# Output-accumulator (z) tiles moved from one rotating pool per phase to single-slot pools with an explicit reuse order, plus the phase-boundary order of the operand split and one copy's engine

A Trainium2 kernel in Tile, reviewed for correctness before it was run.

## The reference

~~~python
import math
import jax
import jax.numpy as jnp
from jax import lax
import numpy as np
D_MODEL = 1024
BATCH = 1
SEQ = 4096
DEPTH = 1
DEC_BATCH = 8
DEC_SEQ = 8
PAST_LEN = 4096
PAGE_SIZE = 128
HEAD_DIM = 64
ATTN_HEADS = D_MODEL // 128
KV_HEADS = max(1, ATTN_HEADS // 4)
Q_PER_KV = ATTN_HEADS // KV_HEADS
ATTN_DIM = ATTN_HEADS * HEAD_DIM
KV_DIM = KV_HEADS * HEAD_DIM
WINDOW = 128
ATTN_BLOCK = WINDOW
MEM_HEADS = 4
MEM_DIM = MEM_HEADS * HEAD_DIM
N_MEM = 256
CONV_DIM = D_MODEL - ATTN_DIM - MEM_DIM
CONV_W = 3
CONV_BUF = CONV_W - 1
MIX_DIM = CONV_DIM + ATTN_DIM + MEM_DIM
IN_DIM = 4 * CONV_DIM + 2 * ATTN_DIM + 2 * KV_DIM + 2 * MEM_DIM
RMS_EPS = 1e-6
kernel_name = "hymba_conv_swa_sink_memxattn_step"
def _rmsnorm(x, g):
    xf = x.astype(jnp.float32)
    r = lax.rsqrt(jnp.mean(xf * xf, axis=-1, keepdims=True) + RMS_EPS)
    return (xf * r).astype(x.dtype) * g
def _split_cols(z):
    sizes = (CONV_DIM, CONV_DIM, CONV_DIM, CONV_DIM,
             ATTN_DIM, KV_DIM, KV_DIM, ATTN_DIM, MEM_DIM, MEM_DIM)
    idx, acc = [], 0
    for s in sizes[:-1]:
        acc += s
        idx.append(acc)
    return jnp.split(z, idx, axis=-1)
def _sink_attend(q, k, v, sink, mask):
    s = jnp.einsum('...qkgd,...skd->...kgqs', q, k).astype(jnp.float32) * (HEAD_DIM ** -0.5)
    s = jnp.where(mask, s, -jnp.inf)
    sk = sink.astype(jnp.float32)[:, :, None]
    m = jnp.maximum(jnp.max(s, axis=-1), sk)
    p = jnp.exp(s - m[..., None])
    p = p / (jnp.sum(p, axis=-1) + jnp.exp(sk - m))[..., None]
    return jnp.einsum('...kgqs,...skd->...qkgd', p.astype(v.dtype), v)
def _window_prompt(q, k, v, sink):
    b, s = q.shape[0], q.shape[1]
    nb = s // ATTN_BLOCK
    qb = q.reshape(b, nb, ATTN_BLOCK, KV_HEADS, Q_PER_KV, HEAD_DIM)
    kb = k.reshape(b, nb, ATTN_BLOCK, KV_HEADS, HEAD_DIM)
    vb = v.reshape(b, nb, ATTN_BLOCK, KV_HEADS, HEAD_DIM)
    kk = jnp.concatenate([jnp.concatenate([jnp.zeros_like(kb[:, :1]), kb[:, :-1]], axis=1), kb], axis=2)
    vv = jnp.concatenate([jnp.concatenate([jnp.zeros_like(vb[:, :1]), vb[:, :-1]], axis=1), vb], axis=2)
    a = jnp.arange(ATTN_BLOCK)[:, None]
    j = jnp.arange(2 * ATTN_BLOCK)[None, :]
    diff = a + ATTN_BLOCK - j
    blk = jnp.arange(nb)[:, None, None]
    valid_key = (blk * ATTN_BLOCK + j[None] - ATTN_BLOCK) >= 0
    mask = (diff >= 0)[None] & (diff < WINDOW)[None] & valid_key
    o = _sink_attend(qb, kk, vv, sink, mask[None, :, None, None])
    return o.reshape(b, s, ATTN_DIM)
def _window_sample(q, k, v, buf_k, buf_v, sink):
    n, t = q.shape[0], q.shape[1]
    kk = jnp.concatenate([buf_k, k], axis=1)
    vv = jnp.concatenate([buf_v, v], axis=1)
    i = jnp.arange(t)[:, None]
    j = jnp.arange(WINDOW + t)[None, :]
    diff = i + WINDOW - j
    mask = (diff >= 0) & (diff < WINDOW)
    o = _sink_attend(q, kk, vv, sink, mask)
    return o.reshape(n, t, ATTN_DIM), kk[:, -WINDOW:], vv[:, -WINDOW:]
def _mem_attend(q, mk, mv):
    s = jnp.einsum('nthd,nmhd->nhtm', q, mk).astype(jnp.float32) * (HEAD_DIM ** -0.5)
    p = jax.nn.softmax(s, axis=-1)
    o = jnp.einsum('nhtm,nmhd->nthd', p.astype(mv.dtype), mv)
    return o.reshape(q.shape[0], q.shape[1], MEM_DIM)
def _layer(x, conv_buf, buf_k, buf_v, mem_k, mem_v, g_pre, g_post, w_in, conv_w, sink, w_out, prompt):
    n, t = x.shape[0], x.shape[1]
    h = _rmsnorm(x, g_pre)
    z = h @ w_in
    cb, cc, ch, cg, q, k, v, ag, mq, mg = _split_cols(z)
    u = cc * ch
    up = jnp.concatenate([conv_buf, u], axis=1)
    conv = conv_w[0] * up[:, 0:t] + conv_w[1] * up[:, 1:t + 1] + conv_w[2] * up[:, 2:t + 2]
    out_a = jax.nn.silu(cg) * cb * conv
    new_conv = up[:, -CONV_BUF:]
    q = q.reshape(n, t, KV_HEADS, Q_PER_KV, HEAD_DIM)
    k = k.reshape(n, t, KV_HEADS, HEAD_DIM)
    v = v.reshape(n, t, KV_HEADS, HEAD_DIM)
    sink_g = sink.reshape(KV_HEADS, Q_PER_KV)
    if prompt:
        o_b = _window_prompt(q, k, v, sink_g)
        new_k, new_v = k[:, -WINDOW:], v[:, -WINDOW:]
    else:
        o_b, new_k, new_v = _window_sample(q, k, v, buf_k, buf_v, sink_g)
    out_b = jax.nn.silu(ag) * o_b
    o_c = _mem_attend(mq.reshape(n, t, MEM_HEADS, HEAD_DIM), mem_k, mem_v)
    out_c = jax.nn.silu(mg) * o_c
    y = jnp.concatenate([out_a, out_b, out_c], axis=-1) @ w_out
    return x + _rmsnorm(y, g_post), new_conv, new_k, new_v
def setup_inputs(seed: int = 0) -> dict:
    key = jax.random.key(seed)
    ks = jax.random.split(key, 20)
    f32 = jnp.float32
    nrm = lambda k, shp, sc: jax.random.normal(k, shp, f32) * sc
    return {
        "x_prompt": nrm(ks[0], (BATCH, SEQ, D_MODEL), 1.0),
        "x_sample": nrm(ks[1], (DEC_BATCH, DEC_SEQ, D_MODEL), 1.0),
        "mem_prompt": nrm(ks[2], (BATCH, N_MEM, D_MODEL), 1.0),
        "cache_win_k": nrm(ks[3], (DEPTH, DEC_BATCH, WINDOW, KV_HEADS, HEAD_DIM), 1.0),
        "cache_win_v": nrm(ks[4], (DEPTH, DEC_BATCH, WINDOW, KV_HEADS, HEAD_DIM), 1.0),
        "state_conv": nrm(ks[5], (DEPTH, DEC_BATCH, CONV_BUF, CONV_DIM), 1.0),
        "cache_mem_k": nrm(ks[6], (DEPTH, DEC_BATCH, N_MEM, MEM_HEADS, HEAD_DIM), 1.0),
        "cache_mem_v": nrm(ks[7], (DEPTH, DEC_BATCH, N_MEM, MEM_HEADS, HEAD_DIM), 1.0),
        "norm_pre": 1.0 + nrm(ks[8], (DEPTH, D_MODEL), 0.05),
        "norm_post": 1.0 + nrm(ks[9], (DEPTH, D_MODEL), 0.05),
        "norm_mem": 1.0 + nrm(ks[10], (DEPTH, D_MODEL), 0.05),
        "w_in": nrm(ks[11], (DEPTH, D_MODEL, IN_DIM), D_MODEL ** -0.5),
        "conv_w": nrm(ks[12], (DEPTH, CONV_W, CONV_DIM), CONV_W ** -0.5),
        "attn_sinks": nrm(ks[13], (DEPTH, ATTN_HEADS), 0.5),
        "w_mem_kv": nrm(ks[14], (DEPTH, D_MODEL, 2 * MEM_DIM), D_MODEL ** -0.5),
        "w_out": nrm(ks[15], (DEPTH, MIX_DIM, D_MODEL), MIX_DIM ** -0.5),
    }
def reference(x_prompt, x_sample, mem_prompt, cache_win_k, cache_win_v, state_conv,
              cache_mem_k, cache_mem_v, norm_pre, norm_post, norm_mem, w_in, conv_w,
              attn_sinks, w_mem_kv, w_out):
    xp, xs = x_prompt, x_sample
    bp, m = mem_prompt.shape[0], mem_prompt.shape[1]
    wkp, wvp, cvp, mkp, mvp, wks, wvs, cvs = [], [], [], [], [], [], [], []
    for l in range(DEPTH):
        mkv = _rmsnorm(mem_prompt, norm_mem[l]) @ w_mem_kv[l]
        mk = mkv[..., :MEM_DIM].reshape(bp, m, MEM_HEADS, HEAD_DIM)
        mv = mkv[..., MEM_DIM:].reshape(bp, m, MEM_HEADS, HEAD_DIM)
        zero_buf = jnp.zeros((xp.shape[0], CONV_BUF, CONV_DIM), xp.dtype)
        xp, cb_p, k_p, v_p = _layer(xp, zero_buf, None, None, mk, mv, norm_pre[l], norm_post[l],
                                    w_in[l], conv_w[l], attn_sinks[l], w_out[l], True)
        xs, cb_s, k_s, v_s = _layer(xs, state_conv[l], cache_win_k[l], cache_win_v[l],
                                    cache_mem_k[l], cache_mem_v[l], norm_pre[l], norm_post[l],
                                    w_in[l], conv_w[l], attn_sinks[l], w_out[l], False)
        wkp.append(k_p); wvp.append(v_p); cvp.append(cb_p); mkp.append(mk); mvp.append(mv)
        wks.append(k_s); wvs.append(v_s); cvs.append(cb_s)
    return (xp, xs, jnp.stack(wkp), jnp.stack(wvp), jnp.stack(cvp), jnp.stack(mkp), jnp.stack(mvp),
            jnp.stack(wks), jnp.stack(wvs), jnp.stack(cvs))
_drawn_inputs = setup_inputs
def setup_inputs(seed=0):
    import zlib
    import numpy as np
    out = dict(_drawn_inputs(seed))
    spreads = {}
    factors = {'attn_sinks': 8.0}
    for name, (base, spread) in spreads.items():
        noise = np.random.default_rng([zlib.crc32(name.encode()), seed]).standard_normal(out[name].shape)
        drawn = base * np.exp(spread * noise) if base else spread * noise
        out[name] = jnp.asarray(drawn.astype(out[name].dtype))
    for name, factor in factors.items():
        out[name] = (out[name] * factor).astype(out[name].dtype)
    return out
~~~

## The kernel before

This version passed the check below.

Parts that the change does not touch are left out, as marked.

~~~python
from contextlib import ExitStack
import concourse.bass as bass
import concourse.tile as tile
from concourse import mybir
from concourse.masks import make_identity
from concourse._compat import with_exitstack
F32 = mybir.dt.float32
F32R = mybir.dt.float32r
U8 = mybir.dt.uint8
AF = mybir.ActivationFunctionType
ALU = mybir.AluOpType
AX = mybir.AxisListType
P = 128
D = 1024
KT = D // P
KH = KT // 2
HD = 64
NS = 64
NB = 8
NT = 4096 + NS
HW = 260
NBLK = NT // (2 * HW)
CT = 256
NCH = 4096 // CT
EPS = 1e-6
SCALE = 0.125
NEG = -3.0e38
PRODUCTS = (("A11", "B11"), ("A12", "B21"), ("S2", "T2"), ("S3", "T3"), ("S1", "T1"), ("S4", "B22"), ("A22", "T4"))
NP_ = len(PRODUCTS)
PHASES = (((8, 9), (14, 15), (16, 17), (12, 13)), ((0, 1), (2, 3), (4, 5), (6, 7)), ((10, 11), (18, 19), (20, 21)))
PLAIN_BLOCKS = 2
# ... lines 32 to 34 left out
def hybrid_layer(ctx: ExitStack, tc: tile.TileContext, a: dict):
    nc = tc.nc
    TE, V, S, G, DMA = nc.tensor, nc.vector, nc.scalar, nc.gpsimd, nc.sync
    const = ctx.enter_context(tc.tile_pool(name="const", bufs=1))
    tiny = ctx.enter_context(tc.tile_pool(name="tiny", bufs=3))
    gpre = const.tile([P, KT], F32, name="gpre")
    DMA.dma_start(gpre, a["gpre"])
    ident = const.tile([P, P], F32, name="ident")
    make_identity(nc, ident)
    ones = const.tile([P, P], F32, name="ones")
    G.memset(ones, 1.0)
    mhalf = const.tile([P, 8], F32, name="mhalf")
    G.memset(mhalf, -0.5)
    S.mul(tiny.tile([P, 8], F32, tag="mx", name="table"), mhalf, 1.0)
    gmem = const.tile([P, KT], F32, name="gmem")
    convw = const.tile([P, 2, 3], F32, name="convw")
    zs = const.tile([P, 14, NS], F32, name="zs")
    mix_s = const.tile([P, 8, NS], F32, name="mix_s")
# ... lines 53 to 55 left out
    sd = {}
    qd = tc.dram_tile([2, 7, P, NT], F32R, name="qd")
    vd = tc.dram_tile([P, NT], F32, name="vd")
    md = tc.dram_tile([KT, P, NT], F32, name="md")
    wa = ctx.enter_context(tc.tile_pool(name="wa", bufs=3 * NP_))
    pa = ExitStack()
    wb_stack = ExitStack()
    wb = wb_stack.enter_context(tc.tile_pool(name="wb", bufs=NP_, side="right"))
    psa = ExitStack()
    hxp = pa.enter_context(tc.tile_pool(name="hx", bufs=6))
    hp = pa.enter_context(tc.tile_pool(name="hp", bufs=2))
    own = ExitStack()
    def open_phase(ph):
        nonlocal tp, zp, natp, pa2, pa1
        if ph == 0:
            natp = own.enter_context(tc.tile_pool(name="nat", bufs=2))
            tp = own.enter_context(tc.tile_pool(name="t0", bufs=7))
        zp = own.enter_context(tc.tile_pool(name=f"z{ph}", bufs=(5, 7, 3)[ph]))
        if ph > 0:
            tp = own.enter_context(tc.tile_pool(name=f"t{ph}", bufs=(9, 4)[ph - 1]))
        if ph != 1:
            psa.close()
            pa2 = psa.enter_context(tc.tile_pool(name=f"pa{ph}", bufs=2, space=bass.MemoryType.PSUM))
            if ph == 2:
                pa1 = psa.enter_context(tc.tile_pool(name="pa1", bufs=1, space=bass.MemoryType.PSUM))
    tp = zp = natp = pa2 = pa1 = None
    def accumulator(i, w, name):
        if w == 2:
            return pa2.tile([P, 2, 512], F32, tag="xy"[i % 2], name=name, bufs=2 if pa1 is None else 1)
        return pa1.tile([P, 1, 512], F32, tag="xy"[i % 2], name=name)
    def z_tile(w, name):
        return zp.tile([P, w, 2, HW], F32, tag=f"z{w}", name=name)
    late = []
    def flush():
        for fn in late:
            fn()
        late.clear()
    store_queue = [G]
    def store(dst, src):
        if store_queue[0] is G:
            G.dma_start(dst, src)
        else:
            late.append(lambda: DMA.dma_start(dst, src))
    def temp(name):
        return tp.tile([P, 2 + 2 * HW], F32, tag="t", name=name)
    def w_slot(qi, name):
        return (wa if qi < 3 else wb).tile([P, 2, 512], F32R, tag="w", name=name)
    def w_raw(pair, o):
        return a["w_in"][pair[int(o[1]) - 1]][:, 512 * (int(o[2]) - 1) : 512 * int(o[2])]
    def w_split(w, raw):
        copy = S.copy(w[:, 0], raw)
        if store_queue[0] is DMA:
            tc.keep_in_program_order(copy)
        V.tensor_tensor(w[:, 1], raw, f(w[:, 0]), op=ALU.subtract)
    def w_load(ph, qi, o):
# ... lines 111 to 114 left out
    def w_sums(pair, step, keep):
        t = sums_of.setdefault(pair, {})
        if step == 0:
            for o in ("A21", "A22", "A11", "A12"):
                t[o] = temp(f"ws{pair[0]}{o}")[:, :512]
                DMA.dma_start(t[o], w_raw(pair, o))
        elif step == 1:
            s1 = temp(f"ws{pair[0]}S1")[:, :512]
            V.tensor_tensor(s1, t["A21"], t["A22"], op=ALU.add)
# ... lines 124 to 138 left out
    def x_load(b, o):
        kh, g0 = int(o[1]) - 1, (2 * b + int(o[2]) - 1) * HW
        t = hxp.tile([P, KH, HW], F32, tag="hx", name=f"xl{b}{o}")
# ... lines 142 to 148 left out
    RG = 104
# ... lines 150 to 152 left out
    def rows_load(b, again=False):
        rows[b] = (temp(f"rb{b}")[:, : 2 * HW] if again else natp.tile([P, 2 * HW], F32, tag="rb", name=f"rb{b}"))
        DMA.dma_start(rows[b], rowd[b].partition_broadcast(P))
    def row_load(j, queue=DMA):
        if j < 5 * NBLK:
            g = RG * j - NS
            if 2 <= j < 10 or 12 <= j < 14:
                t = (wa if j < 7 or j == 12 else wb).tile([P, 2, 512], F32, tag="w", name=f"nat{j}")
                t = nat[j] = t.rearrange("p a n -> p (a n)")
            else:
                t = nat[j] = natp.tile([P, D], F32, tag="nat", name=f"nat{j}")
# ... lines 164 to 168 left out
    def row_step():
# ... lines 170 to 173 left out
        if i == 0:
            nat["r"] = tiny.tile([P, 8], F32, tag="r", name=f"r{b}", bufs=2)
        r, t = nat["r"], nat.pop(j)
        S.activation(t[:RG], t[:RG], AF.Square, accum_out=r[:RG, i : i + 1])
        if j in (10, 11) or j >= 14:
            row_load(after_nat[0], S)
            after_nat[0] += 1
# ... lines 181 to 193 left out
    def rows_product():
        acc = pa2.tile([P, 2, 512], F32, tag="y", name="rows_y", bufs=2)[:, :, :HW]
        for half in range(2):
            TE.matmul(acc[:, half], ones[:RG], nat["diag"][:, HW * half : HW * half + HW], start=True, stop=True)
        rows[PLAIN_BLOCKS] = natp.tile([P, 2 * HW], F32, tag="rb", name="rb_first")
        S.copy(rows[PLAIN_BLOCKS].rearrange("p (a n) -> p a n", a=2), acc)
    def row_queue():
        for b in [b for b, n in row_spreads.items() if n == 1]:
# ... lines 202 to 212 left out
    def scale(x, b, o):
        rb = rows[b][:, HW * (int(o[2]) - 1) : HW * int(o[2])]
        V.tensor_tensor(x, x, rb.unsqueeze(1).to_broadcast([P, KH, HW]), op=ALU.mult)
        if b >= PLAIN_BLOCKS or o != "B12":
            store(hd[b][o], x)
    def t_sum(ph, b, o):
        ops = xs[ph, b]
        if o in ("T1", "T2"):
            ops[o] = hxp.tile([P, KH, HW], F32, tag="hx", name=f"x{ph}_{b}{o}")
# ... lines 222 to 228 left out
    def split(src, name):
        hi = hp.tile([P, KH, HW], F32R, tag="hi", name=f"hi{name}")
        lo = hp.tile([P, KH, HW], F32R, tag="lo", name=f"lo{name}")
        S.copy(hi, src)
        V.tensor_tensor(lo, src, f(hi), op=ALU.subtract)
        return hi, lo
# ... lines 235 to 241 left out
    def evict(p, banks, z1, z2):
# ... lines 243 to 245 left out
        if p == 0:
            S.copy(h(z2, 1), c)
        elif p == 1:
            add(h(z1, 0), h(z2, 1))
        elif p == 2:
            add(h(z1, 1), h(z2, 1))
        elif p == 3:
            add(h(z2, 0), h(z1, 1))
        elif p == 4:
            add(h(z2, 1), h(z2, 0))
            add(h(z1, 1), h(z1, 1))
        elif p == 5:
            add(h(z1, 1), h(z1, 1))
        else:
# ... lines 260 to 264 left out
    def finish_parts(b, z, idx, zsi):
        z = flat(z)
        if b == 0:
            S.copy(zs[:, zsi, :], z[:, :NS])
        if idx == 0 and b == NBLK - 1:
            kl = temp("kl")
            S.copy(kl[:, :P], z[:, 2 * HW - P :])
            store(a["o_kp"], kl[:, :P])
        hi = temp(f"zh{b}_{idx}")[:, : 2 * HW].bitcast(F32R)
        S.copy(hi, z)
        lo = (temp("kl_")[:, : 2 * HW] if idx == 0 else z).bitcast(F32R)
        V.tensor_tensor(lo, z, f(hi), op=ALU.subtract)
        store(f(qd[0, idx, :, tokens(b)]), f(hi))
        store(f(qd[1, idx, :, tokens(b)]), f(lo))
    def finish_v(b, z):
        t = temp(f"v{b}")[:, : 2 * HW]
        S.copy(t, flat(z))
        if b == 0:
            S.copy(zs[:, 5, :], t[:, :NS])
        if b == NBLK - 1:
            store(a["o_vp"], t[:, 2 * HW - P :])
# ... lines 286 to 294 left out
    ub_prev = [None, None]
    def finish_conv_gate(b, ct, zg):
        zg = flat(zg)
        th = temp(f"cth{b}_{ct}")[:, : 2 * HW]
        S.activation(th, zg, AF.Tanh, scale=0.5)
        V.scalar_tensor_tensor(zg, th, 1.0, zg, op0=ALU.add, op1=ALU.mult)
    def finish_conv(b, ct, zc, zh, zg, zb):
        zc, zh, zg, zb = (flat(z) for z in (zc, zh, zg, zb))
        n = 2 * HW
        ns = NS if b == 0 else 0
        m = n - ns
        V.scalar_tensor_tensor(zg, zb, 0.5, zg, op0=ALU.mult, op1=ALU.mult)
        ub = temp(f"ub{b}_{ct}")[:, : 2 + m]
        if ns:
            us = tiny.tile([P, NB, 10], F32, tag="us", name=f"us{ct}", bufs=2)
            tc.keep_in_program_order(DMA.dma_start(us[:, :, 0:2], a["convst"][ct]))
            V.memset(ub[:, 0:2], 0.0)
            V.tensor_tensor(us[:, :, 2:10], zc[:, :ns].rearrange("p (b t) -> p b t", b=NB),
                            zh[:, :ns].rearrange("p (b t) -> p b t", b=NB), op=ALU.mult)
            store(a["o_convs"][ct], us[:, :, 8:10])
        else:
            V.tensor_copy(ub[:, 0:2], ub_prev[ct])
        V.tensor_tensor(ub[:, 2:], zc[:, ns:], zh[:, ns:], op=ALU.mult)
        ub_prev[ct] = tiny.tile([P, 2], F32, tag=f"tail{ct}", name=f"tail{b}_{ct}", bufs=2)
        V.tensor_copy(ub_prev[ct], ub[:, m : m + 2])
        if b == NBLK - 1:
            store(a["o_convp"][ct], ub_prev[ct])
        acc = temp(f"cacc{b}_{ct}")[:, :n]
        parts = [(ub, acc[:, ns:n], m, None)]
        if ns:
            parts.append((us, acc[:, :ns].rearrange("p (b t) -> p b t", b=NB), 8, 1))
        for u, dst, w, batched in parts:
            for i in range(3):
                src = u[:, :, i : i + w] if batched else u[:, i : i + w]
                if i == 0:
                    V.tensor_scalar(dst, src, convw[:, ct, 0:1], None, op0=ALU.mult)
                else:
                    V.scalar_tensor_tensor(dst, src, convw[:, ct, i : i + 1], dst, op0=ALU.mult, op1=ALU.add)
        V.tensor_tensor(acc, acc, zg, op=ALU.mult)
        store(md[ct, :, tokens(b)], acc)
        if ns:
            S.copy(mix_s[:, ct, :], acc[:, :ns])
    def finish(ph, b, zz, second):
        jobs = []
        for qi, pair in enumerate(PHASES[ph]):
            z, ct = zz[qi // 2][second][:, qi % 2], pair[second]
            if ct < 8:
                if not second and qi % 2:
                    jobs.append(lambda z=z, c=ct // 4: finish_conv_gate(b, c, z))
                elif second and qi % 2:
                    z1, z2 = zz[qi // 2]
                    zq = z1[:, 0], z2[:, 0], z1[:, 1], z2[:, 1]
                    jobs.append(lambda zq=zq, c=ct // 4: finish_conv(b, c, *zq))
            elif ct == 13:
                jobs.append(lambda z=z: finish_v(b, z))
            elif ct in (8, 9, 14, 15, 16, 17):
                idx, zsi = (ct - 6, ct + 4) if ct < 12 else (ct - 10, ct - 8)
                jobs.append(lambda z=z, idx=idx, zsi=zsi: finish_gate(b, z, idx, zsi))
            else:
                idx, zsi = (0, 4) if ct == 12 else (ct - 9, ct) if ct < 12 else (ct - 15, ct - 18)
                jobs.append(lambda z=z, idx=idx, zsi=zsi: finish_parts(b, z, idx, zsi))
        return jobs
    ws = {}
    hs = {}
    xs = {}
    steps = [(ph, b, p) for ph in range(3) for b in range(0 if ph else PLAIN_BLOCKS, NBLK) for p in range(NP_)]
    open_phase(0)
    def h_load(i):
        if i < len(steps) and steps[i][0] == 2:
            ph, b, p = steps[i]
            o = PRODUCTS[p][1]
            t = hxp.tile([P, KH, HW], F32, tag="hx", name=f"x{ph}_{b}{o}")
            DMA.dma_start(t, hd[b][o])
            xs.setdefault((ph, b), {})[o] = t
    def h_split(i):
        if i < len(steps):
            ph, b, p = steps[i]
            o = PRODUCTS[p][1]
            hs[i] = split(xs[ph, b][o], f"{ph}_{b}{o}")
    def x_of(ph, b, o):
        if ph == 0 or b < PLAIN_BLOCKS:
            t = x_load(b, o)
        else:
            t = hxp.tile([P, KH, HW], F32, tag="hx", name=f"x{ph}_{b}{o}")
            DMA.dma_start(t, hd[b][o])
        xs.setdefault((ph, b), {})[o] = t
    def x_gain(ph, b, o):
        if ph == 0 or b < PLAIN_BLOCKS:
            gain(xs[ph, b][o], o)
    def x_scale(ph, b, o):
        if ph == 0 or b < PLAIN_BLOCKS:
            scale(xs[ph, b][o], b, o)
    def x_ready(ph, b, o):
# ... lines 388 to 411 left out
    PLAIN = (("A21", "B11", "x"), ("A11", "B11", "y"), ("A22", "B21", "x"), ("A12", "B21", "y"),
             ("A21", "B12", "x"), ("A11", "B12", "y"), ("A22", "B22", "x"), ("A12", "B22", "y"))
    raw0, zz, pending, h0, kept = {}, {}, {}, {}, {}
    def x_split(b, o, meanwhile=lambda: None):
        x = xs[0, b][o]
        h0[b, o] = hi, lo = [hp.tile([P, KH, HW], F32R, tag=n, name=f"{n}0_{b}{o}") for n in ("hi", "lo")]
# ... lines 418 to 423 left out
    def first_w(o, *qs):
        for q in qs or range(4):
            raw0[q, o] = w_load(0, q, o)
    def first_fill(o, q, raw=None):
        ws[0, q, o] = w_slot(q, f"w0_{q}{o}")
        w_split(ws[0, q, o], raw0.pop((q, o)) if raw is None else raw)
    def first_sums(q, k):
        def again(o):
# ... lines 432 to 453 left out
    def plain_jobs(b, s):
# ... lines 455 to 462 left out
        return {
# ... lines 464 to 477 left out
            (1, 6): lambda: [*gains(2, "B12"), *scales(2, "B21", "B12"), *row],
            (1, 7): lambda: [lambda: h_split(0), *gains(2, "B22"), *scales(2, "B22"), lambda: t_sum(0, 2, "T1"), *row,
                             *z_rows(1, 1)],
        }[b, s]()
# ... lines 482 to 494 left out
    def plain_block(b):
        banks, zz[b] = {}, [[None, None], [None, None]]
        for s, (wo_, ho, tag) in enumerate(PLAIN):
# ... lines 498 to 501 left out
            for q in range(4):
                if q % 2 == 0 and not adds:
                    banks[q // 2, tag] = accumulator("xy".index(tag), 2, f"c0_{b}_{q}_{s}")
                product(ws[0, q, wo_], h0[b, ho], banks[q // 2, tag][:, q % 2], not adds, adds)
                if adds and q % 2:
                    if half == 0:
                        zz[b][q // 2][row] = z_tile(2, f"z0_{b}_{q}_{row}")
                    S.copy(zz[b][q // 2][row][:, :, half], banks[q // 2, tag][:, :, :HW])
                upto = len(jobs) * (q + 1) // 4
                for fn in jobs[done:upto]:
                    fn()
                done = upto
    in_order = ExitStack()
    in_order.enter_context(tc.manual_schedule(engines={mybir.EngineType.PE, mybir.EngineType.DVE, mybir.EngineType.SP,
                                                       mybir.EngineType.Activation, mybir.EngineType.Pool}))
    x_of(0, 0, "B11")
    first_w("A21")
    first_w("A11", 0, 1)
    x_of(0, 0, "B21")
    idle = accumulator(1, 2, "idle")
    for _ in range(12):
        TE.matmul(idle[:, 0, :P], ones, ident, start=True, stop=True)
    x_split(0, "B11", lambda: first_fill("A21", 0))
    for q in range(4):
        if q > 0:
# ... lines 527 to 535 left out
    pending[3] = [lambda: first_sums(3, 1), lambda: first_fills(3, "S4")]
    right = ctx.enter_context(ExitStack())
    pre_stack, mem_stack = ExitStack(), ExitStack()
    mss = const.tile([P, 4], F32, name="mss")
    third = {}
    def third_start():
        keep = right.enter_context(tc.tile_pool(name="memkv", bufs=1, side="right"))
        third["mk"] = keep.tile([P, 2, 4, 256], F32R, name="mk")
        third["mkv"] = keep.tile([P, 2, 512], F32, name="mkv")
        sink, nsink = (keep.tile([P, 8], F32, name=n) for n in ("sink", "nsink"))
        third["sink"], third["nsink"] = sink, nsink
        wmask = third["wmask"] = keep.tile([P, 2, P], U8, name="wmask")
        negs = third["negs"] = keep.tile([P, 2, P], F32, name="negs")
# ... lines 549 to 553 left out
        third["pre"] = pre_stack.enter_context(tc.tile_pool(name="pre", bufs=1, side="right"))
        third["mem"] = mem_stack.enter_context(tc.tile_pool(name="mem", bufs=3, side="right"))
        third["ps"] = psa.enter_context(tc.tile_pool(name="psm", bufs=2, space=bass.MemoryType.PSUM))
        tc.keep_in_program_order(DMA.dma_start(gmem, a["gmem"]))
    def mem_load(k):
        xm = third["mem"].tile([P, 256], F32, tag="xm", name=f"xm{k}")
        DMA.dma_start(xm, a["memt"][:, k, :])
        wm = third["mem"].tile([P, 512], F32, tag="wm", name=f"wm{k}")
# ... lines 562 to 572 left out
    def mem_product(k):
        if k == 0:
            third["acc"] = [third["ps"].tile([P, 512], F32, tag="m", name=f"mem_acc{m}") for m in range(2)]
        xm, wm = third.pop(k)
        S.mul(xm, xm, gmem[:, k : k + 1])
        for m in range(2):
            TE.matmul(third["acc"][m], xm[:, m * P : (m + 1) * P], wm, start=k == 0, stop=k == KT - 1)
    def mem_out():
        for m in range(2):
            o = third["mkv"][:, m, :]
            V.tensor_scalar(o, third["acc"][m], mss[:, 2 * m : 2 * m + 1], None, op0=ALU.mult)
            store(a["o_memk"][m * P : (m + 1) * P, :], o[:, 0:256])
            store(a["o_memv"][m * P : (m + 1) * P, :], o[:, 256:512])
    def mem_keys():
        mk, mkv = third["mk"], third["mkv"]
        t = third["ps"].tile([P, 512], F32, tag="m", name="mkt").rearrange("p (j m k) -> p j m k", j=2, m=2)
# ... lines 589 to 591 left out
        for hh in range(2):
            src = t[hh * 64 : hh * 64 + 64].rearrange("p j m k -> p j (m k)")
            hi = mk[hh * 64 : hh * 64 + 64, 0, hh:4:2, :]
            for half in (hh, 1 - hh):
                r = slice(half * 64, half * 64 + 64)
                S.copy(mk[r, 0, hh:4:2, :], src)
                V.tensor_tensor(mk[r, 1, hh:4:2, :], src, f(hi), op=ALU.subtract)
    def third_jobs(b, p):
        n = NP_ * (b - 1) + p
        jobs = []
        if 0 <= n < KT:
# ... lines 603 to 626 left out
    def next_fill(nph, q, o):
        ws[nph, q, o] = w_slot(q, f"w{nph}_{q}{o}")
        w_split(ws[nph, q, o], raws.pop((q, o)))
    def next_loads(o, rows_place=False):
        jobs = []
        for h in range(2):
            def pair(h=h):
                t = natp.tile([P, D], F32, tag="nat", name=f"wn{h}{o}") if rows_place else None
# ... lines 635 to 645 left out
    def wo_split(j):
        k, h = divmod(j, 2)
        wo[k][h] = wa.tile([P, 2, 512], F32R, tag="w", name=f"wo{k}_{h}")
        w_split(wo[k][h], wo_raw.pop(j))
    last = NBLK - 1
    SWITCH = {(0, last - 1, 6): lambda: next_loads("A11", True),
              (0, last, 1): lambda: [*next_fills("A11"), *next_loads("A12"), *next_loads("S2", True)],
              (0, last, 3): lambda: [*next_fills("A12"), *next_fills("S2")],
              (1, 0, 0): lambda: next_loads("S3"),
              (1, 0, 1): lambda: next_loads("S1"),
              (1, 0, 2): lambda: [*next_fills("S3"), *next_loads("S4")],
              (1, 0, 3): lambda: [*next_fills("S1"), *next_loads("A22")],
              (1, 0, 4): lambda: next_fills("S4"),
              (1, 0, 5): lambda: next_fills("A22")}
    def input_projection():
        for i, (ph, b, p) in enumerate(steps):
            if ph > 0 and b == 0 and p == 0:
                for fn in pending.pop(i, ()):
                    fn()
                flush()
                in_order.close()
                store_queue[0] = DMA
                own.close()
                if ph == 2:
                    wb_stack.close()
                open_phase(ph)
                if ph == 2:
                    third_start()
            quads = range(len(PHASES[ph]))
            flush()
            h_load(i + 3)
            h_split(i + 1)
            jobs = list(pending.pop(i, ()))
            if ph < 2:
                jobs += next_block(ph, b, p)
            if ph == 2:
                jobs += third_jobs(b, p)
            if (ph, b) in sums_at and p in (2, 3, 4):
                jobs.append(lambda pair=sums_at[ph, b], k=p - 2: w_sums(pair, k, sums_to[pair]))
            if i > 0 and steps[i - 1][0] == 1 and steps[i - 1][1] == NBLK - 1:
                o = PRODUCTS[steps[i - 1][2]][0]
                for q in range(len(PHASES[2])):
                    jobs.append(lambda q=q, o=o: next_load(2, q, o))
                    pending.setdefault(i + 1, []).append(lambda q=q, o=o: next_fill(2, q, o))
# ... lines 690 to 698 left out
            for q in quads:
                w = min(2, len(quads) - q // 2 * 2)
                if q % 2 == 0:
                    if p < 2:
                        zz[b][q // 2][1 - p] = z_tile(w, f"z{ph}_{b}_{q}_{1 - p}")
                    acc = accumulator(i, w, f"c{ph}_{b}_{q}_{p}")
                product(ws[ph, q, PRODUCTS[p][0]], hs[i], acc[:, q % 2])
                if q % 2 == w - 1:
                    evict(p, acc, *zz[b][q // 2])
                upto = len(jobs) * (q + 1) // len(quads)
                for fn in jobs[done:upto]:
                    fn()
                done = upto
            if p >= 5:
                ends = finish(ph, b, zz[b], p - 5)
                now = 2 if ph == 0 and b < NBLK - 1 else len(ends)
                pending.setdefault(i + 1, []).extend(ends[:now])
                pending.setdefault(i + 2, []).extend(ends[now:])
        for i in sorted(pending):
            for fn in pending[i]:
                fn()
        flush()
    chunks = {}
    def open_attention():
        nonlocal ps, mixp, qp, pp
        own.close()
        mem_stack.close()
        psa.close()
        pa.close()
        ps = ctx.enter_context(tc.tile_pool(name="ps", bufs=1, space=bass.MemoryType.PSUM))
        mixp = ctx.enter_context(tc.tile_pool(name="mixp", bufs=2))
        qp = att.enter_context(tc.tile_pool(name="qp", bufs=2))
        pp = att.enter_context(tc.tile_pool(name="pp", bufs=2))
    ps = mixp = qp = pp = yp = None
    att = ctx.enter_context(ExitStack())
    def psum(tag, name):
        return ps.tile([P, 512], F32, tag=tag, name=name, bufs={"z": 3, "s": 2, "t": 2}.get(tag, 1))
    class Pipe:
# ... lines 737 to 741 left out
        def start(self):
# ... lines 743 to 750 left out
            if self.waiting:
                self.new = [self.waiting.pop(0)]
                next(self.new[0][0])
        def drain(self):
            while self.waiting or self.new or self.first or self.third:
                self.start()
    def both_values(o, left, right):
        n = len(left)
        for i in range(n):
            for half, steps in enumerate((left, right)):
# ... lines 761 to 763 left out
    class Chunk:
        def __init__(self, c):
            self.c = c
            self.t0 = NS + CT * c
            self.ts = slice(self.t0, self.t0 + CT)
        def load_keys(self):
            c, t0 = self.c, self.t0
            self.kst = (qp if c else third["pre"]).tile([P, 4, P + CT], F32R, tag="k", name=f"kst{c}")
            lo = P if c == 0 else 0
            if c == 0:
                G.memset(f(self.kst[:, :, 0:P]), 0.0)
            for kvh in range(2):
                for half in range(2):
                    G.dma_start(self.kst[half * 64 : half * 64 + 64, 2 * kvh : 2 * kvh + 2, lo:],
                                  qd[:, 0, kvh * 64 : kvh * 64 + 64, t0 - P + lo : t0 + CT].rearrange("a p n -> p a n"))
            self.vT = (qp if c else third["pre"]).tile([P, CT], F32, tag="vT", name=f"vT{c}")
            DMA.dma_start(self.vT, vd[:, self.ts])
        def load_queries(self):
            self.q = (qp if self.c else third["pre"]).tile([P, 12, CT], F32R, tag="q", name=f"q{self.c}")
# ... lines 783 to 787 left out
        def load_mix(self):
            self.mix = (yp if self.c % 3 == 2 else mixp).tile([P, KT, CT], F32, tag="mix", name=f"mix{self.c}", bufs=1 if self.c % 3 == 2 else 2)
            DMA.dma_start(self.mix, md[:, :, self.ts].rearrange("k p n -> p k n"))
        def values(self, vt_prev):
            self.vts = [vt_prev]
            for i in range(2):
                t = psum("t", f"vtp{self.c}_{i}")
                TE.transpose(t[:, 0:P], self.vT[:, i * P : i * P + P], ident)
                vt = qp.tile([P, P], F32, tag="v", name=f"vt{self.c}_{i}", bufs=5)
                S.copy(vt, t[:, 0:P])
                self.vts.append(vt)
        def pairs(self):
# ... lines 800 to 810 left out
        def cross_unit(self, h, pts):
            c, nb = self.c, CT // P
            q = self.q[:, h]
            p = pp.tile([P, nb, 256], F32, tag="p", name=f"xp{c}_{h}")
            mx, nm, den, rd = (tiny.tile([P, 4], F32, tag=n, name=f"x{n}{c}_{h}") for n in ("mx", "nm", "den", "rd"))
# ... lines 816 to 827 left out
            for kt in range(2):
# ... lines 829 to 831 left out
                pt = pp.tile([P, CT], F32, tag="xpt", name=f"xpt{c}_{h}_{kt}", bufs=6)
                (S.copy if kt else V.tensor_copy)(pt, t[:, :CT])
                pts.append(pt)
        def window_pair(self, i):
# ... lines 836 to 842 left out
        def window_unit(self, i, kvh, steps):
            b = 2 * self.c + i
            first = b == 0
            sm = pp.tile([P, 4, P], F32, tag="sm", name=f"sm{b}_{kvh}")
            for half in range(2):
                s = psum("s", f"ws{b}_{kvh}_{half}")
                s3 = s.rearrange("p (h k) -> p h k", h=2)
                for hh in range(2):
                    for part in range(2):
                        TE.matmul(s3[:, hh, :], self.q[:, 4 + 2 * (2 * half + hh) + kvh, i * P : i * P + P],
                                  self.kst[:, 2 * kvh + part, i * P : i * P + 2 * P], start=part == 0, stop=part == 1)
                S.copy(sm[:, 2 * half : 2 * half + 2, :], s3[:, :, P : 2 * P])
                V.copy_predicated(sm[:, 2 * half : 2 * half + 2, :], third["wmask"], third["negs"] if first else s3[:, :, 0:P])
            mx = tiny.tile([P, 4], F32, tag="mx", name=f"wmx{b}_{kvh}")
            V.tensor_reduce(mx, sm, axis=AX.X, op=ALU.max)
            nm = tiny.tile([P, 4], F32, tag="nm", name=f"wnm{b}_{kvh}")
            V.scalar_tensor_tensor(nm, mx, -SCALE, third["nsink"][:, 4 * kvh : 4 * kvh + 4], op0=ALU.mult, op1=ALU.min)
            es = tiny.tile([P, 4], F32, tag="es", name=f"wes{b}_{kvh}")
            V.tensor_tensor(es, nm, third["sink"][:, 4 * kvh : 4 * kvh + 4], op=ALU.add)
            S.activation(es, es, AF.Exp)
            den = tiny.tile([P, 4], F32, tag="den", name=f"wden{b}_{kvh}")
# ... lines 864 to 867 left out
            rd = tiny.tile([P, 4], F32, tag="rd", name=f"wrd{b}_{kvh}")
# ... lines 869 to 875 left out
            pt = pp.tile([P, 512], F32, tag="pt", name=f"wpt{b}_{kvh}", bufs=3)
            S.copy(pt, t)
            p3 = pt.rearrange("p (h q) -> p h q", h=4)
            if not first:
                pv = pp.tile([P, 512], F32, tag="pv", name=f"wpv{b}_{kvh}", bufs=3)
# ... lines 881 to 891 left out
    def transpose_to(dst, srcs, name):
        t = psum("t", name)
        off = 0
        for s_, r in srcs:
            TE.transpose(t[:r, off : off + P], s_, ident)
            off += P
        S.copy(dst, t[: srcs[0][1], :off])
    def sample_mem(sp, bh):
        nb = NB // 2
        km = sp.tile([P, 2, nb, 256], F32, tag="km", name=f"skm{bh}")
        vm = sp.tile([P, 2, nb, 256], F32, tag="vm", name=f"svm{bh}")
# ... lines 903 to 906 left out
        qb = sp.tile([P, 2, nb, 32], F32, tag="qb", name=f"sqm{bh}")
# ... lines 908 to 919 left out
        mx, nm, den, rd = (tiny.tile([P, 4], F32, tag=n, name=f"sm{n}{bh}") for n in ("mx", "nm", "den", "rd"))
        V.tensor_reduce(mx[:, 0:1], s, axis=AX.X, op=ALU.max)
        V.tensor_scalar(nm[:, 0:1], mx[:, 0:1], -SCALE, None, op0=ALU.mult)
        p = sp.tile([P, 256], F32, tag="p", name=f"smp{bh}")
# ... lines 924 to 927 left out
        pt = sp.tile([P, 2, P], F32, tag="pt", name=f"smpt{bh}")
# ... lines 929 to 936 left out
        on = sp.tile([P, 256], F32, tag="on", name=f"smon{bh}")
        S.copy(on, o)
        yield
        t = psum("t", f"smot{bh}")
# ... lines 941 to 943 left out
        for j in range(2):
            for hh in range(2):
                r = slice(hh * 64, hh * 64 + 64)
                c0 = (2 * j + hh) * 8
                V.scalar_tensor_tensor(mix_s[r, 2 + j, :].rearrange("p (b t) -> p b t", b=NB)[:, bs], t4[r, j, :, c0 : c0 + 8],
                                       0.5, zs[r, 12 + j, :].rearrange("p (b t) -> p b t", b=NB)[:, bs],
                                       op0=ALU.mult, op1=ALU.mult)
        yield
    def sample_window(sp):
        kc = sp.tile([P, NB, P], F32, name="skc")
        vc = sp.tile([P, NB, P], F32, name="svc")
        DMA.dma_start(kc, a["cwk"])
        DMA.dma_start(vc, a["cwv"])
        msk = sp.tile([P, 4, 192], U8, name="smask")
        neg = sp.tile([P, 4, 192], F32, name="sneg")
        DMA.dma_start(neg, a["smask"])
        scol = sp.tile([P, 2], F32, name="scol")
        DMA.dma_start(scol[:, 0:1], a["sinkcol"])
        qb = sp.tile([P, NB, 64], F32, name="sqw")
# ... lines 963 to 972 left out
        vn = sp.tile([64, P], F32, name="svn")
        transpose_to(vn, [(zs[:, 5, :], 64)], "svnt")
        sm = sp.tile([P, 4, 192], F32, name="ssm")
        for half in range(2):
            s = psum("s", f"sws{half}")
            s3 = s.rearrange("p (h k) -> p h k", h=2)
            for i in range(2):
# ... lines 980 to 983 left out
                TE.matmul(s3[:, i, P:192], qb[:, 2 * pr : 2 * pr + 2, :].rearrange("p b c -> p (b c)"), zs[:, 4, :],
                          start=True, stop=True)
            S.copy(sm[:, 2 * half : 2 * half + 2, :], s3[:, :, 0:192])
        V.copy_predicated(sm, msk, neg)
        mx = tiny.tile([P, 4], F32, tag="mx", name="swmx")
        V.tensor_reduce(mx, sm, axis=AX.X, op=ALU.max)
        nm = tiny.tile([P, 4], F32, tag="nm", name="swnm")
        V.tensor_scalar(nm, mx, -SCALE, scol[:, 1:2], op0=ALU.mult, op1=ALU.min)
        es = tiny.tile([P, 4], F32, tag="es", name="swes")
        S.activation(es, nm, AF.Exp, bias=scol[:, 0:1])
        den = tiny.tile([P, 4], F32, tag="den", name="swden")
# ... lines 995 to 997 left out
        rd = tiny.tile([P, 4], F32, tag="rd", name="swrd")
# ... lines 999 to 1002 left out
        pt = sp.tile([P, 4, P], F32, name="swpt")
        transpose_to(pt.rearrange("p a b -> p (a b)"), [(sm[:, i, 0:P], P) for i in range(4)], "swt0")
        ptn = sp.tile([64, 4, P], F32, name="swptn")
# ... lines 1006 to 1013 left out
        for j in range(4):
            for kvh in range(2):
                r = slice(kvh * 64, kvh * 64 + 64)
                c0 = (kvh * 4 + j) * 8
                V.scalar_tensor_tensor(mix_s[r, 4 + j, :].rearrange("p (b t) -> p b t", b=NB), o3[r, :, c0 : c0 + 8], 0.5,
                                       zs[r, 6 + j, :].rearrange("p (b t) -> p b t", b=NB), op0=ALU.mult, op1=ALU.mult)
        tc.keep_in_program_order(DMA.dma_start(a["o_kn"], zs[:, 4:6, :]))
# ... lines 1021 to 1028 left out
    for c in range(2):
# ... lines 1030 to 1032 left out
        for i in range(8 * c, 8 * c + 8):
            pipe.start()
            if i == 9:
                pre_stack.close()
                yp = ctx.enter_context(tc.tile_pool(name="yp", bufs=2, side="right"))
                chunk_load(2)
            if i == 13:
                chunks[2].load_mix()
    gpost = wa.tile([P, 2, 512], F32, tag="w", name="gpost").rearrange("p a n -> p (a n)")
    DMA.dma_start(gpost, a["gpost"].partition_broadcast(P))
    G.tensor_scalar(gpost, gpost, float(D) ** 0.5, None, op0=ALU.mult)
    class Block:
        def __init__(self, b):
            self.b, self.m = b, NS if b == 32 else P
        def load(self):
            b, m = self.b, self.m
            self.xr = yp.tile([P, D], F32, tag="xr", name=f"xr{b}")
            DMA.dma_start(self.xr[:m], a["x_s"] if b == 32 else a["x_p"][b * P : (b + 1) * P, :])
        def split(self):
            parts = lambda n: wa.tile([P, 2, 512], F32R, tag="w", name=n).rearrange("p a (b n) -> p (a b) n", n=P)
            b = self.b
            hi = parts(f"mh{b}")
            if b == 32:
                S.copy(hi[:, :, 0:NS], mix_s)
                V.tensor_tensor(hi[:, :, NS:P], mix_s, f(hi[:, :, 0:NS]), op=ALU.subtract)
                self.hl = [hi]
                return
            src = chunks[b // 2].mix[:, :, (b % 2) * P : (b % 2) * P + P]
            lo = parts(f"ml{b}")
            S.copy(hi, src)
            V.tensor_tensor(lo, src, f(hi), op=ALU.subtract)
            self.hl = [hi, lo]
        def run(self, last, start):
            b, m = self.b, self.m
            yn = yp.tile([P, D], F32, tag="yn", name=f"yn{b}", bufs=1)
            dst = a["o_ys"] if b == 32 else a["o_yp"][b * P : (b + 1) * P, :]
            st = tiny.tile([P, 4], F32, tag="ms", name=f"yst{b}")
            parts = [(0, 512), (512, 768), (768, D)] if last else [(0, 512), (512, D)]
            for p, (c0, c1) in enumerate(parts):
                acc = psum("z", f"y{b}_{p}")[:, : c1 - c0]
                j, passes = 0, 3 if m == P else 2
                for k in range(KT):
                    if k in (2, 6):
                        start()
                    for l, r in ((0, 0), (1, 0), (0, 1)) if m == P else ((0, 0), (0, 1)):
                        TE.matmul(acc, self.hl[l][:, k], wo[k][c0 // 512][:, r, c0 % 512 : c0 % 512 + c1 - c0], start=j == 0, stop=j == passes * KT - 1)
                        j += 1
                if m < P:
                    S.copy(yn[:m, c0:c1], acc[m : 2 * m])
                    V.tensor_tensor(acc[:m], acc[:m], yn[:m, c0:c1], op=ALU.add)
                end = last and p == 2
                if not end:
                    V.tensor_tensor(yn[:m, c0:c1], acc[:m], gpost[:m, c0:c1], op=ALU.mult)
                S.activation((psum("t", "sq") if end else acc)[:m, : c1 - c0], acc[:m], AF.Square, accum_out=st[:m, p : p + 1])
                if last and p == 1:
                    V.tensor_tensor(st[:m, 0:1], st[:m, 0:1], st[:m, 1:2], op=ALU.add)
            p = len(parts) - 1
            V.tensor_scalar(st[:m, 3:4], st[:m, 0:1], st[:m, p : p + 1], D * EPS, op0=ALU.add, op1=ALU.add)
            G.tensor_tensor(st[:m, 3:4], st[:m, 3:4], mhalf[:m, 0:1], op=ALU.pow)
            if last:
                V.tensor_tensor(yn[:m, 768:D], acc[:m], gpost[:m, 768:D], op=ALU.mult)
            for cs in (slice(0, 512), slice(512, D)) if last else (slice(0, D),):
                V.scalar_tensor_tensor(self.xr[:m, cs], yn[:m, cs], st[:m, 3:4], self.xr[:m, cs], op0=ALU.mult, op1=ALU.add)
# ... lines 1096 to 1125 left out
    sm = ctx.enter_context(tc.tile_pool(name="smem", bufs=1))
    sw = ctx.enter_context(tc.tile_pool(name="swin", bufs=1))
# ... lines 1128 to 1142 left out
_OUTS = {
# ... lines 1144 to 1147 left out
def _layout(np, i):
# ... lines 1149 to 1179 left out
    o["sinkcol"] = np.tile(np.repeat(i["attn_sinks"][0], 8), 2).reshape(128, 1)
# ... lines 1181 to 1199 left out
def kernel(**inputs):
# ... lines 1201 to 1208 left out
    for name, arr in lay.items():
        arrays[f"in_{name}"] = arr
        args[name] = nc.dram_tensor(f"in_{name}", arr.shape, _mybir.dt.from_np(arr.dtype), kind="ExternalInput").ap()
    for name, shape in _OUTS.items():
        args[name] = nc.dram_tensor(name, shape, _mybir.dt.float32, kind="ExternalOutput").ap()
# ... lines 1214 to 1235 left out
~~~

## The change

The change pins each z tile of the Strassen-style projection to a known address. `z_tile` pops single-slot pools from a list, and `z_done` returns them in the order in which the finishing jobs release them. Four pools outlive the phase 0 to 1 boundary, and the phase 2 pools that are popped first are laid over places that are already idle, so the next phase's first evictions need not wait for the last finishing work. At a phase boundary the operand split now comes before that finishing work, and one small `mix_s` copy moves from the Scalar engine to the Vector engine.

~~~diff
--- before.py
+++ after.py
@@ -64,28 +64,44 @@
     psa = ExitStack()
     hxp = pa.enter_context(tc.tile_pool(name="hx", bufs=6))
     hp = pa.enter_context(tc.tile_pool(name="hp", bufs=2))
     own = ExitStack()
+    kept_z = ExitStack()
+    zp, used = {}, {1: [], 2: []}
+    def z_pool(where, name, w=2):
+        return where.enter_context(tc.tile_pool(name=name, bufs=1))
     def open_phase(ph):
-        nonlocal tp, zp, natp, pa2, pa1
+        nonlocal tp, natp, pa2, pa1
         if ph == 0:
+            z = [z_pool(kept_z, f"z{n}") for n in range(4)]
             natp = own.enter_context(tc.tile_pool(name="nat", bufs=2))
-            tp = own.enter_context(tc.tile_pool(name="t0", bufs=7))
-        zp = own.enter_context(tc.tile_pool(name=f"z{ph}", bufs=(5, 7, 3)[ph]))
-        if ph > 0:
-            tp = own.enter_context(tc.tile_pool(name=f"t{ph}", bufs=(9, 4)[ph - 1]))
+            zp[2] = [*z, z_pool(own, "z4")]
+            kept_z.z4 = zp[2][-1]
+        elif ph == 1:
+            zp[2].remove(kept_z.z4)
+            zp[2][:0] = [z_pool(own, f"z{n}") for n in (5, 6, 7)]
+        else:
+            z = [z_pool(own, n) for n in ("z10", "z11", "y2", "y3", "z8", "z9", "y0", "y1")]
+            zp[2], zp[1] = [*z[4:6], *z[:2]], [*z[6:], *z[2:4]]
+        tp = own.enter_context(tc.tile_pool(name=f"t{ph}", bufs=(7, 9, 4)[ph]))
         if ph != 1:
             psa.close()
             pa2 = psa.enter_context(tc.tile_pool(name=f"pa{ph}", bufs=2, space=bass.MemoryType.PSUM))
             if ph == 2:
                 pa1 = psa.enter_context(tc.tile_pool(name="pa1", bufs=1, space=bass.MemoryType.PSUM))
-    tp = zp = natp = pa2 = pa1 = None
+    tp = natp = pa2 = pa1 = None
     def accumulator(i, w, name):
         if w == 2:
             return pa2.tile([P, 2, 512], F32, tag="xy"[i % 2], name=name, bufs=2 if pa1 is None else 1)
         return pa1.tile([P, 1, 512], F32, tag="xy"[i % 2], name=name)
     def z_tile(w, name):
-        return zp.tile([P, w, 2, HW], F32, tag=f"z{w}", name=name)
+        pool = zp[w].pop(0)
+        used[w].append(pool)
+        return pool.tile([P, w, 2, HW], F32, tag="z", name=name)
+    def z_done(order):
+        for w in zp:
+            zp[w] += [used[w][i] for i in order if i < len(used[w])]
+            used[w] = []
     late = []
     def flush():
         for fn in late:
             fn()
@@ -332,9 +348,9 @@
                     V.scalar_tensor_tensor(dst, src, convw[:, ct, i : i + 1], dst, op0=ALU.mult, op1=ALU.add)
         V.tensor_tensor(acc, acc, zg, op=ALU.mult)
         store(md[ct, :, tokens(b)], acc)
         if ns:
-            S.copy(mix_s[:, ct, :], acc[:, :ns])
+            V.tensor_copy(mix_s[:, ct, :], acc[:, :ns])
     def finish(ph, b, zz, second):
         jobs = []
         for qi, pair in enumerate(PHASES[ph]):
             z, ct = zz[qi // 2][second][:, qi % 2], pair[second]
@@ -510,8 +526,9 @@
                 upto = len(jobs) * (q + 1) // 4
                 for fn in jobs[done:upto]:
                     fn()
                 done = upto
+        z_done((0, 1, 2, 3))
     in_order = ExitStack()
     in_order.enter_context(tc.manual_schedule(engines={mybir.EngineType.PE, mybir.EngineType.DVE, mybir.EngineType.SP,
                                                        mybir.EngineType.Activation, mybir.EngineType.Pool}))
     x_of(0, 0, "B11")
@@ -659,23 +676,26 @@
               (1, 0, 5): lambda: next_fills("A22")}
     def input_projection():
         for i, (ph, b, p) in enumerate(steps):
             if ph > 0 and b == 0 and p == 0:
+                h_split(i + 1)
                 for fn in pending.pop(i, ()):
                     fn()
                 flush()
                 in_order.close()
                 store_queue[0] = DMA
                 own.close()
                 if ph == 2:
+                    kept_z.close()
                     wb_stack.close()
                 open_phase(ph)
                 if ph == 2:
                     third_start()
             quads = range(len(PHASES[ph]))
             flush()
             h_load(i + 3)
-            h_split(i + 1)
+            if ph == 0 or b > 0 or p > 0:
+                h_split(i + 1)
             jobs = list(pending.pop(i, ()))
             if ph < 2:
                 jobs += next_block(ph, b, p)
             if ph == 2:
@@ -708,8 +728,10 @@
                 upto = len(jobs) * (q + 1) // len(quads)
                 for fn in jobs[done:upto]:
                     fn()
                 done = upto
+            if p == NP_ - 1:
+                z_done((0, 2, 1, 3) if ph == 1 else (2, 3, 0, 1) if ph == 0 else (1, 0))
             if p >= 5:
                 ends = finish(ph, b, zz[b], p - 5)
                 now = 2 if ph == 0 and b < NBLK - 1 else len(ends)
                 pending.setdefault(i + 1, []).extend(ends[:now])
~~~

## The check

The check is the build for the chip, then a run in the instruction-level simulator with its race detector on. The run must end, and the outputs must be finite and agree with the reference within bounds. The ways it can end:

A. it passes
B. a data race: two accesses to the same memory (SBUF, PSUM or DRAM) that nothing orders, a PSUM bank conflict among them
C. a semaphore race: a wait that different increments can meet, or an increment or clear that is not ordered with a wait and can change what the wait sees
D. deadlock or hang: instructions wait on each other for ever, whether the build finds the cycle, the simulator stops, or the run times out
E. NaN or inf turns up in an output or on the way
F. wrong values: finite, but they differ from the reference by more than the check allows
G. a read of memory that was never written or still holds another tile's data, or an access out of bounds
H. the build refuses the kernel: no space, an operand or instruction that the hardware rules do not allow, or a check of the builder such as low-precision accumulation
I. the chip stops the program with an error

## The review, before the run

**Reuse order of the z pools, phase 0 (all engines in program order).** This is where a wrong order would deadlock. Each block pops four tiles: second-row pair 0 and pair 1 (s0, s1), then first-row f0, f1.
- Plain blocks return them as (0,1,2,3). Block 0 takes z0..z3, and block 1 takes z4, z0, z1, z2. So s0, s1 and f0 of the previous block must be free in that order. The old five-slot pool also needed three slots back by the same point.
- Blocks 2 to 7 use (2,3,0,1), so the list is leftover, f0, f1, s0, s1. With `now = 2`, f0 is finished in step p=6. f1 and s0 are finished in the next block's p=0, and s1 in its p=1.
- The next block first writes the leftover and f0 at p=0, then f1 and s0 at p=1. Every release precedes its reuse in code. s1 becomes the leftover.

**Phase 0 to 1.**
- After block 7 the list is [z2,z0,z1,z3,z4], so `zp[2].remove(kept_z.z4)` finds its pool.
- For the last block `now` is `len(ends)`. All finishing jobs not yet run are therefore in `pending.pop(i)` and run before `own.close()`.
- Closing order is t0, z4, nat, above the kept z0..z3. That is last-in, first-out.

**Phase 1.**
- The start list is [5,6,7,2,0,1,3], with order (0,2,1,3). Both `finish_conv` jobs of block b run in step (b+1, 0).
- Block b+1 takes three leftovers and then s0 of block b, first written at p=1, which is after its release.
- No deferred store reads a z tile here, since `store(md...)` reads `acc`.
- Block 7 uses 7, 1, 2, 0, which leaves z3, z5 and z6 idle.

**Phase 2.**
- `zp[2]` is z8..z11 and `zp[1]` is y0..y3. Each block pops two of each width, and reuse is two blocks later.
- The deferred stores of `lo`, which is in place in z, are flushed by step (b+1, 1), before the reuse at (b+2, 0).
- `i < len(used[w])` holds for order (1,0).
- `kept_z.close()` follows `own.close()`, and no pending job that touches z remains.

**Space.** This is the place that deserves the least trust.
- Phase 2 z memory goes from 3×(4160+2080) = 18720 to 24960 bytes per partition.
- The other large left-side pools are wa 86016, hx 24960, hp 16640 and t2 about 8448.
- On the right: memkv about 13632, pre 19456, mem 9216. The total is about 203.3 thousand bytes plus const and tiny.
- The unchanged phase 1 total is about 204.4 thousand bytes plus the same const and tiny, and it already built. Phase 2 stays about 1 KB below it, unless the omitted lines of the memory part allocate something further. The four columns of `mss` suggest half rows in existing slots, not a new full-row tile.

**`h_split(i + 1)` moved ahead.**
- It reads `xs[ph, 0]["B21"]`. For phase 2 that was loaded by `h_load` two steps earlier.
- For phase 1 the steady state already splits at the head of a step, before its jobs, so the operand is prepared in the previous block.
- The `hi`/`lo` slot it takes belonged to step i-1, whose products are already issued. For those products PE does not depend on the pending work behind the split.
- The guard `ph == 0 or b > 0 or p > 0` makes each split happen exactly once.

**Smaller points found safe.**
- `V.tensor_copy(mix_s...)` is an fp32 SBUF copy with the same values. Tile tracks its dependency.
- PSUM pools and accumulator tags are unchanged, so bank use stays as before.
- Tile shapes agree with their pools: z pools hold only w=2 and y pools only w=1.
- Every half of z is written by `evict` or the plain copy before it is read, as before.
- The overlaid pools (y0+y1 over z6, z8 over z3) are ordered by Tile's releases.
- No semaphore is written by hand.

Chances: A 0.83, B 0.02, C 0.01, D 0.05, E 0.01, F 0.02, G 0.02, H 0.04, I 0.00.

Forecast: A

## The result

The version passed the check.

## An earlier try

An earlier version of this change deadlocked:

~~~text
DeadlockException: Deadlock detected!
Tile z0_7_0_0_4105 (needed by I-4140, InstTensorTensor from kernel.py::257) is waiting for a slot of tag 'z' of pool 'z0' (bufs=1); all of that tag's slots are held by z0_6_2_1_3566.
Tile wn1S2_4169 (needed by I-4170, InstDMACopy from kernel.py::638) is waiting for a slot of tag 'nat' of pool 'nat' (bufs=2); all of that tag's slots are held by wn0S2_4152, wn1A11_3976.
If the tiles on a line above must be live at the same time, raise bufs= for their tag or give some of them another tag.
  line 1229, in kernel: with _tile.TileContext(nc) as tc:
~~~

From that version to this one:

~~~diff
--- before.py
+++ after.py
@@ -60,49 +60,53 @@
     wa = ctx.enter_context(tc.tile_pool(name="wa", bufs=3 * NP_))
     pa = ExitStack()
     wb_stack = ExitStack()
     wb = wb_stack.enter_context(tc.tile_pool(name="wb", bufs=NP_, side="right"))
     psa = ExitStack()
     hxp = pa.enter_context(tc.tile_pool(name="hx", bufs=6))
     hp = pa.enter_context(tc.tile_pool(name="hp", bufs=2))
     own = ExitStack()
     kept_z = ExitStack()
-    zp, zn = {}, {}
+    zp, used = {}, {1: [], 2: []}
     def z_pool(where, name, w=2):
         return where.enter_context(tc.tile_pool(name=name, bufs=1))
     def open_phase(ph):
         nonlocal tp, natp, pa2, pa1
         if ph == 0:
             z = [z_pool(kept_z, f"z{n}") for n in range(4)]
             natp = own.enter_context(tc.tile_pool(name="nat", bufs=2))
             zp[2] = [*z, z_pool(own, "z4")]
+            kept_z.z4 = zp[2][-1]
         elif ph == 1:
-            z = zp[2]
-            zp[2] = [*(z_pool(own, f"z{n}") for n in (5, 6, 7)), z[3], z[2], z[0], z[1]]
+            zp[2].remove(kept_z.z4)
+            zp[2][:0] = [z_pool(own, f"z{n}") for n in (5, 6, 7)]
         else:
-            names = ("z8", "z9", "y0", "y1", "z10", "y2")
-            z = [z_pool(own, n) for n in names]
-            zp[2], zp[1] = [z[0], z[1], z[4]], [z[2], z[3], z[5]]
-        zn.update({1: 0, 2: 0})
+            z = [z_pool(own, n) for n in ("z10", "z11", "y2", "y3", "z8", "z9", "y0", "y1")]
+            zp[2], zp[1] = [*z[4:6], *z[:2]], [*z[6:], *z[2:4]]
         tp = own.enter_context(tc.tile_pool(name=f"t{ph}", bufs=(7, 9, 4)[ph]))
         if ph != 1:
             psa.close()
             pa2 = psa.enter_context(tc.tile_pool(name=f"pa{ph}", bufs=2, space=bass.MemoryType.PSUM))
             if ph == 2:
                 pa1 = psa.enter_context(tc.tile_pool(name="pa1", bufs=1, space=bass.MemoryType.PSUM))
     tp = natp = pa2 = pa1 = None
     def accumulator(i, w, name):
         if w == 2:
             return pa2.tile([P, 2, 512], F32, tag="xy"[i % 2], name=name, bufs=2 if pa1 is None else 1)
         return pa1.tile([P, 1, 512], F32, tag="xy"[i % 2], name=name)
     def z_tile(w, name):
-        zn[w] += 1
-        return zp[w][(zn[w] - 1) % len(zp[w])].tile([P, w, 2, HW], F32, tag="z", name=name)
+        pool = zp[w].pop(0)
+        used[w].append(pool)
+        return pool.tile([P, w, 2, HW], F32, tag="z", name=name)
+    def z_done(order):
+        for w in zp:
+            zp[w] += [used[w][i] for i in order if i < len(used[w])]
+            used[w] = []
     late = []
     def flush():
         for fn in late:
             fn()
         late.clear()
     store_queue = [G]
     def store(dst, src):
         if store_queue[0] is G:
             G.dma_start(dst, src)
@@ -517,18 +521,19 @@
                 product(ws[0, q, wo_], h0[b, ho], banks[q // 2, tag][:, q % 2], not adds, adds)
                 if adds and q % 2:
                     if half == 0:
                         zz[b][q // 2][row] = z_tile(2, f"z0_{b}_{q}_{row}")
                     S.copy(zz[b][q // 2][row][:, :, half], banks[q // 2, tag][:, :, :HW])
                 upto = len(jobs) * (q + 1) // 4
                 for fn in jobs[done:upto]:
                     fn()
                 done = upto
+        z_done((0, 1, 2, 3))
     in_order = ExitStack()
     in_order.enter_context(tc.manual_schedule(engines={mybir.EngineType.PE, mybir.EngineType.DVE, mybir.EngineType.SP,
                                                        mybir.EngineType.Activation, mybir.EngineType.Pool}))
     x_of(0, 0, "B11")
     first_w("A21")
     first_w("A11", 0, 1)
     x_of(0, 0, "B21")
     idle = accumulator(1, 2, "idle")
     for _ in range(12):
@@ -718,18 +723,20 @@
                         zz[b][q // 2][1 - p] = z_tile(w, f"z{ph}_{b}_{q}_{1 - p}")
                     acc = accumulator(i, w, f"c{ph}_{b}_{q}_{p}")
                 product(ws[ph, q, PRODUCTS[p][0]], hs[i], acc[:, q % 2])
                 if q % 2 == w - 1:
                     evict(p, acc, *zz[b][q // 2])
                 upto = len(jobs) * (q + 1) // len(quads)
                 for fn in jobs[done:upto]:
                     fn()
                 done = upto
+            if p == NP_ - 1:
+                z_done((0, 2, 1, 3) if ph == 1 else (2, 3, 0, 1) if ph == 0 else (1, 0))
             if p >= 5:
                 ends = finish(ph, b, zz[b], p - 5)
                 now = 2 if ph == 0 and b < NBLK - 1 else len(ends)
                 pending.setdefault(i + 1, []).extend(ends[:now])
                 pending.setdefault(i + 2, []).extend(ends[now:])
         for i in sorted(pending):
             for fn in pending[i]:
                 fn()
         flush()
~~~

## Which parts matter

Each of these was run through the same check:

- the change without its part at lines 336 to 336 (from `S.copy(mix_s[:, ct, :], acc[:, :ns])`) of the kernel before: passed the check

## Why

**What decides: the order in which phase 0 returns its pools.** Each block from `PLAIN_BLOCKS` on pops four z tiles. At p=0 it takes the second-row tiles of pair 0 and pair 1 (s0, s1), and at p=1 the first-row tiles (f0, f1).

The finishing jobs free them in another order. With `now = 2 if ph == 0 and b < NBLK - 1`, block b's f0 is finished in its own step p=6. Its f1 and s0 are finished in step (b+1, 0), and its s1 only in step (b+1, 1).

**The earlier try.** It handed pools out by `(zn[w] - 1) % len(zp[w])`, so block b took pools 4b to 4b+3 modulo 5.
- Block 6 took z4, z0, z1, z2, so z0 held its s1, the reported holder `z0_6_2_1`.
- Block 7 took z3, z4, z0, z1, so z0 was wanted for its f0, the reported waiter `z0_7_0_0`.

In code order the holder is written first, in block 6. The waiter's first write is `add(h(z1, 0), h(z2, 1))` in step (7, 1), after the product of q=1. The holder's finishing jobs are queued for that same step.

Of that step's jobs, only those allowed by `upto = len(jobs) * (q + 1) // len(quads)` at q=0 come before that write. Release and reuse therefore shared one step, and the build found a deadlock there.

**The version that passed.** `z_done` in phase 0 appends used[2], used[3], used[0], used[1]. After block 6 (z1, z2, z4, z0) the list is [z3, z4, z0, z1, z2]. Block 7 again takes z3, z4, z0, z1, but z0 now held block 6's f1 and z1 its s0. Both are finished in step (7, 0), one step before they are wanted. Block 6's s1 sits in z2, which block 7 never pops.

Returning (0, 1, 2, 3) after blocks 2 to 7 would restore the rotation of the earlier try.

**Phase 1.** The order (0, 2, 1, 3) with seven pools means a block after the first takes three places idle for longer, and as its fourth the previous block's s0. That place is first written at p=1, after the finishing jobs of step (b+1, 0). The next-block reuse of s0 rests on the first `finish_conv` job of block b running in that step.

**Phase boundaries.** `own.close()` precedes `kept_z.close()`, so pools close last opened, first closed. `zp[2].remove(kept_z.z4)` drops the one list entry whose pool `own` has closed. Without it phase 1 would pop a closed pool (not run).

**Phase 2.** Four pools of each width serve two pops per block, so a place returns two blocks later. The larger z area (24960 bytes per partition against 18720) fitted, since the build went through.

**The split at the boundary.** The early `h_split(i + 1)` and the guard `if ph == 0 or b > 0 or p > 0` are exact complements, so every step is split once. This part was not run alone.

**The engine change.** Leaving `S.copy(mix_s[:, ct, :], acc[:, :ns])` in place also passed, so the result does not depend on it.

**Not settled.** The same s1-to-f0 reuse occurs in blocks 3 to 6 of the earlier try, yet the report names block 7. Block 7 differs by the `SWITCH` jobs, which also bring in the tiles of the second wait, on `nat`. `wn1A11` is freed by the A11 fills, whose `w_split` needs the Vector engine, and that engine is in program order. How the two waits close into a cycle depends on lines left out. The report says nothing about the earlier try's phase 1 and phase 2 orders.

## On a chip

The slot order is settled when the kernel is built, so a chip run mainly leaves open whether the new placement saves any time; nothing shown measures that. By the Trainium skill's page "SBUF — State Buffer", an fp32 SBUF copy on the Vector engine can take the port pair shared with GpSimd, so moving the `mix_s` copy may block GpSimd work while it runs. That is a question of speed, not of values.

## The review in hindsight

The review was right, and the step that decided it was the release table for phase 0: "f1 and s0 are finished in the next block's p=0, and s1 in its p=1", followed by "Every release precedes its reuse in code." That is the very point on which the earlier try failed, where the previous block's s1 was wanted in the step that finishes it. The closing list "[z2,z0,z1,z3,z4]" and the phase 1 leftovers "z3, z5 and z6" also come out of the code when counted.

The weighting is uneven. The review opened the reuse order with "This is where a wrong order would deadlock", then wrote of space, "This is the place that deserves the least trust." Its chances nevertheless put D (0.05) just above H (0.04). Replacing a five-slot pool, which can give any free slot, by five single-slot pools removes that freedom. The return order is also where the earlier try is known to have failed.

## What to carry to other kernels

When one pool of n slots becomes n pools of one slot, a tile can no longer take whichever slot is free. List, step by step, where each tile is last accessed, deferred stores included, and where its named place is next written, and, with the engines in program order, see that the release comes before that write in code, because a plain rotation follows allocation order rather than release order. Check the last block before a phase switch separately: the earlier rotation was reported stuck there, where the job list differs.
